# A change to a kernel

A Trainium2 kernel in Tile for eight cores. Each change is traced through the code before it is run; then its result is given, and at the end why.

## The inputs

From the reference program:

~~~python
D_MODEL = 1024
BATCH = 1
SEQ = 512
DEPTH = 2
RW_HEADS = 8
RW_HEAD_DIM = 64
RW_WIDTH = RW_HEADS * RW_HEAD_DIM
RW_DECAY_RANK = 64
RW_ICLR_RANK = 64
RW_GATE_RANK = 160
RW_GN_EPS = 64e-5
RW_PROJ = 3 * RW_WIDTH + RW_DECAY_RANK + RW_ICLR_RANK + RW_GATE_RANK
SC_WIDTH = 512
SC_CONV = 3
SC_PROJ = 3 * SC_WIDTH
AB_PROJ = RW_PROJ + SC_PROJ
AB_OUT_IN = RW_WIDTH + SC_WIDTH
DIL_PATTERNS = ((128, 1), (512, 4), (2048, 16))
N_GROUPS = 3
DIL_HEADS = 8
DIL_HEAD_DIM = 64
DIL_WIDTH = DIL_HEADS * DIL_HEAD_DIM
DIL_PROJ = N_GROUPS * 3 * DIL_WIDTH
BLOCK = 128
N_BUCKETS = 32
MAX_DISTANCE = 2048
D_FF = 4 * D_MODEL
N_EVEN = (DEPTH + 1) // 2
N_ODD = DEPTH // 2
DEEPNORM_ALPHA = (2 * DEPTH) ** 0.25
DEEPNORM_BETA = (8 * DEPTH) ** -0.25
LN_EPS = 1e-5
kernel_name = 'hybrid_rwkv7_shortconv_dilated_attn_trunk'
_drawn_inputs = setup_float32
def setup_float32(seed: int = 0) -> dict:
    key = jax.random.key(0)
    ks = iter(jax.random.split(key, 32))
    D = D_MODEL
    def nrm(shape, s):
        return s * jax.random.normal(next(ks), shape, jnp.float32)
    return {
        'x': nrm((BATCH, SEQ, D), 1.0),
        'c': nrm((BATCH, D), 1.0),
        'ada_w': nrm((DEPTH, D, 6 * D), 0.1 * D ** -0.5),
        'ada_b': nrm((DEPTH, 6 * D), 0.01),
        'ln_g': 1.0 + nrm((DEPTH, 2, D), 0.02),
        'ln_b': nrm((DEPTH, 2, D), 0.02),
        'ab_w_in': nrm((N_EVEN, D, AB_PROJ), D ** -0.5),
        'rw_mu': jax.random.uniform(next(ks), (N_EVEN, RW_PROJ), jnp.float32),
        'rw_w0': -2.0 + nrm((N_EVEN, RW_WIDTH), 1.0),
        'rw_w_up': nrm((N_EVEN, RW_DECAY_RANK, RW_WIDTH), RW_DECAY_RANK ** -0.5),
        'rw_a0': nrm((N_EVEN, RW_WIDTH), 0.5),
        'rw_a_up': nrm((N_EVEN, RW_ICLR_RANK, RW_WIDTH), RW_ICLR_RANK ** -0.5),
        'rw_g_up': nrm((N_EVEN, RW_GATE_RANK, RW_WIDTH), RW_GATE_RANK ** -0.5),
        'rw_k_k': 0.85 + nrm((N_EVEN, RW_WIDTH), 0.05),
        'rw_k_a': 1.0 + nrm((N_EVEN, RW_WIDTH), 0.05),
        'rw_r_k': nrm((N_EVEN, RW_HEADS, RW_HEAD_DIM), 0.1),
        'rw_lnx_g': 1.0 + nrm((N_EVEN, RW_WIDTH), 0.02),
        'rw_lnx_b': nrm((N_EVEN, RW_WIDTH), 0.02),
        'sc_conv_w': nrm((N_EVEN, SC_CONV, SC_WIDTH), SC_CONV ** -0.5),
        'ab_w_out': nrm((N_EVEN, AB_OUT_IN, D), DEEPNORM_BETA * AB_OUT_IN ** -0.5),
        'dil_w_qkv': nrm((N_ODD, D, DIL_PROJ), D ** -0.5),
        'dil_w_out': nrm((N_ODD, DIL_WIDTH, D), DEEPNORM_BETA * DIL_WIDTH ** -0.5),
        'rel_bias': nrm((N_BUCKETS, N_GROUPS * DIL_HEADS), 0.5),
        'mlp_w1': nrm((DEPTH, D, D_FF), D ** -0.5),
        'mlp_w2': nrm((DEPTH, D_FF, D), DEEPNORM_BETA * D_FF ** -0.5),
    }
def setup_float32(seed=0):
    import zlib
    import numpy as np
    out = dict(_drawn_inputs(seed))
    spreads = {}
    factors = {'ada_b': 4.023,
     'rw_w_up': 4.352,
     'rw_k_k': 123.112,
     'rw_k_a': 6.986,
     'rw_lnx_g': 77.726,
     'rw_lnx_b': 79.554}
    for name, (base, spread) in spreads.items():
        noise = np.random.default_rng([zlib.crc32(name.encode()), seed]).standard_normal(out[name].shape)
        drawn = base * np.exp(spread * noise) if base else spread * noise
        out[name] = jnp.asarray(drawn.astype(out[name].dtype))
    for name, factor in factors.items():
        out[name] = (out[name] * factor).astype(out[name].dtype)
    return out
def setup_inputs():
    return {k: jnp.asarray(v).astype(jnp.bfloat16) for k, v in setup_float32(0).items()}
~~~

## The kernel

This version passes the check below. Parts that the changes do not touch are left out, as marked.

~~~python
import math
from contextlib import ExitStack
import numpy as np
import ml_dtypes
import concourse.bass as bass
from concourse import mybir
from concourse.kernels.custom_comms.mesh import tile_mesh_allgather_device, tile_mesh_alltoall_device
F32 = mybir.dt.float32
BF = mybir.dt.bfloat16
U16 = mybir.dt.uint16
ALU = mybir.AluOpType
ACT = mybir.ActivationFunctionType
AX = mybir.AxisListType
GROUPS = [list(range(8))]
W8 = ("core_a", "core_b", "hbm")
ALPHA = 4.0 ** 0.25
LN_EPS = 1e-5
# ... lines 18 to 65 left out
def kernel(tc, ins, outs):
    nc = tc.nc
    PE, V, S, G, SY = nc.tensor, nc.vector, nc.scalar, nc.gpsimd, nc.sync
# ... lines 69 to 83 left out
    with ExitStack() as stack:
# ... lines 85 to 88 left out
        def T(shape, dt, name, tag=None, bufs=None):
            return pool[0].tile(shape, dt, name=name, tag=tag or name, bufs=bufs)
        def P(shape, dt, name):
            return sb.tile(shape, dt, name=name)
        def PS(name, dt=F32):
            return psp.tile([128, 512 if dt == F32 else 1024], dt, name=name, tag="ps")
        def mm(out, lhsT, rhs, start=True, stop=True):
            return PE.matmul(out, lhsT, rhs, start=start, stop=stop, skip_group_check=True)
# ... lines 97 to 109 left out
        SY.dma_start(out=ccol[:], in_=ins["c"][0].rearrange("(p a) -> p a", a=1))
        cb = P([128, 448], BF, "cb")
        S.dma_start(out=cb[:, 0:128], in_=c_bf[:, 0:128])
        ident, anti = cb[:, 0:128], cb[:, 128:256]
        bdones, bdC = cb[:, 256:384], cb[:, 384:448]
        ada1 = T([128, 2048], BF, "ada1")
        SY.dma_start(out=ada1[:], in_=ins["ada_w"][0, :, 0:2048])
        adab_r = T([96, 128], BF, "adab_r")
        SY.dma_start(out=adab_r[:], in_=ins["ada_b"][:, :].flatten().rearrange("(a p) -> a p", p=128))
# ... lines 119 to 121 left out
        S.dma_start(out=cb[:, 128:448], in_=c_bf[:, 128:448])
# ... lines 123 to 130 left out
        G.dma_start(out=vrow[3:5, :], in_=rmu[0, 1536:1792].rearrange("(a p) -> a p", p=128))
        G.dma_start(out=vrow[5:6, 0:32], in_=rmu[:, 1792:1824])
        for j, n in enumerate(("rw_w0", "rw_a0", "rw_k_k", "rw_k_a")):
            o_, i_ = dup(vrow[6 + j:7 + j, :], ins[n][:, :])
# ... lines 135 to 138 left out
        epsc = P([128, 4], F32, "epsc")
# ... lines 140 to 145 left out
        ones = P([128, 128], BF, "ones")
# ... lines 147 to 166 left out
        def behind(dma, inst):
            tc.add_manual_dep(
                dma.ins, inst.ins.name,
                mybir.DependencyInfo(mybir.DependencyClass.Sync, mybir.DependencyReason.DATA),
                reason="bulk loads follow the exchange",
            )
        w_lr = T([128, 8, 288], BF, "w_lr")
        wA = T([128, 8, 3, 128], BF, "wA")
        behind(SY.dma_start(out=w_lr[:, 0:4], in_=win[:, 0:4, 1536:1824]), gate1)
        SY.dma_start(out=w_lr[:, 4:8], in_=win[:, 4:8, 1536:1824])
        wup = T([128, 64], BF, "wup")
        SY.dma_start(out=wup[0:64, :], in_=ins["rw_w_up"][0])
        SY.dma_start(out=wup[64:128, :], in_=ins["rw_a_up"][0])
# ... lines 180 to 183 left out
        SY.dma_start(out=mk[:], in_=c_mk[:, :, :])
        vrow2 = T([8, 128], BF, "vrow2")
        G.memset(vrow2[:], 0.0)
        for j, src in enumerate((ins["rw_r_k"][0], ins["rw_lnx_g"][:, :], ins["rw_lnx_b"][:, :])):
            o_, i_ = dup(vrow2[j:j + 1, :], src)
            SY.dma_start(out=o_, in_=i_)
        SY.dma_start(out=vrow2[3:6, 64:128], in_=ins["sc_conv_w"][0])
        gup = T([128, 2, 64], BF, "gup")
        SY.dma_start(out=gup[:, 0, :], in_=ins["rw_g_up"][0, 0:128, :])
        SY.dma_start(out=gup[0:32, 1, :], in_=ins["rw_g_up"][0, 128:160, :])
        ada2 = T([128, 4096], BF, "ada2")
        SY.dma_start(out=ada2[:], in_=ins["ada_w"][0, :, 2048:6144])
        ada3 = T([128, 6144], BF, "ada3")
        SY.dma_start(out=ada3[:], in_=ins["ada_w"][1, :, :])
        lnr = P([64, 128], BF, "lnr")
        SY.dma_start(out=lnr[0:32, :], in_=ins["ln_g"][:, :, :].flatten().rearrange("(a p) -> a p", p=128))
        SY.dma_start(out=lnr[32:64, :], in_=ins["ln_b"][:, :, :].flatten().rearrange("(a p) -> a p", p=128))
        xo = T([64, 1024], BF, "xo")
        SY.dma_start(out=xo[:], in_=ins["x"][0, bass.ds(pid * 64, 64), :])
# ... lines 203 to 205 left out
        SY.dma_start(out=oh[:], in_=c_oh[:, :])
# ... lines 207 to 211 left out
        wout = P([128, 8, 1024], BF, "wout")
# ... lines 213 to 229 left out
        adab = P([128, 96], F32, "adab")
# ... lines 231 to 233 left out
        mod0 = P([128, 48], F32, "mod0")
        mod1 = P([128, 48], F32, "mod1")
# ... lines 236 to 283 left out
        def fill(n=None):
            for _ in range(len(fillers) if n is None else min(n, len(fillers))):
                fillers.pop(0)()
# ... lines 287 to 379 left out
        def prod(name, h, lhs, rhs, add=None, eng=None):
# ... lines 381 to 447 left out
        for h in R2:
            N8[h] = prod("N8", h, N4T[h], N4[h], eng=1)
# ... lines 450 to 453 left out
        for h in R2:
# ... lines 455 to 458 left out
            pks.append(pk[:].rearrange("p (c a t) -> p c a t", c=2, a=2))
        V.copy_predicated(AakT[0], mb(4), pks[0][:, :, 0, :])
        for h in R2:
            DT[h] = prod("DT", h, N8[h], D3T[h], D3T[h], eng=h)
# ... lines 463 to 465 left out
        ptk = [PS("p_tok", BF) for _ in R2]
        for h in R2:
            for c in range(2):
                cs = slice(c * 128, (c + 1) * 128)
                for j, src in enumerate((hp(AR, h)[:, c, 0, :], hp(Bt, h)[:, cs], hp(Kt, h)[:, cs])):
                    PE.transpose(ptk[h][:, (c * 3 + j) * 64:(c * 3 + j + 1) * 64], src, ident[HV[h][0]:HV[h][1], HV[h][0]:HV[h][1]])
        pvv = [ptk[h][:, 0:384].rearrange("p (c j d) -> p c j d", c=2, j=3) for h in R2]
        fill(2)
        for h in R2:
            Q[h] = prod("Q", h, DT[h], No[h])
            QT[h] = prod("QT", h, No[h], DT[h], eng=1)
        pvt = [PS("p_vt") for _ in R2]
# ... lines 478 to 480 left out
        for h in R2:
            S.copy(tok[h][:, :, 1:3, :], pvv[h][:, :, 1:3, :])
            V.tensor_copy(tok[h][:, :, 0, :], pvt[h][:, 0:128].rearrange("p (c d) -> p c d", c=2))
            V.tensor_copy(RHS[h][:, :, 0:64], pvv[h][:, :, 0, :])
        fill(1)
        for h in R2:
            Q2[h] = prod("Q2", h, QT[h], Q[h])
            Q2T[h] = prod("Q2T", h, Q[h], QT[h], eng=1)
# ... lines 489 to 492 left out
        fill()
        for h in R2:
            gateb = V.tensor_copy(RHS[h][:, :, 64:128], pav[:, h * 128:(h + 1) * 128].rearrange("p (c v) -> p c v", c=2))
        G.tensor_add(mgx[0:32, 1:512], mgx[0:32, 1:512], tgx[:, 0:511])
        for h in R2:
            X0[h] = prod("X0", h, DT[h], RHS[h], eng=h)
        p_m2 = PS("p_m2")
        parts = [(ada2, m, m) for m in range(32)] + [(ada3, m, 32 + m) for m in range(48)]
        for w_, m, o_ in parts:
            fillers.append(lambda w_=w_, m=m, o_=o_: mm(p_m2[:, o_:o_ + 1], w_[:, m * 128:(m + 1) * 128], cT[:]))
        mg0 = mixa(p_g0, 128, 4, "g0")
        tg0 = T([128, 512], BF, "shift_g0")
        S.activation(tg0[:], p_g0[:], ACT.Identity, scale=vec[:, 4:5])
        G.tensor_add(mg0[:, 1:512], mg0[:, 1:512], tg0[:, 0:511])
        fill(16)
        for h in R2:
# ... lines 509 to 514 stand in the diff
        sg0 = sigm(gs0[:], ge0[:], mg0[:], 128)
        sg1[0]()
        sg1[1]()
        pm = PS("p_m")
        ph = PS("p_h")
        py = PS("p_y")
        mm(ph[0:64, 0:256], zrow[:, 0:64], zrow[:, 0:256], True, False)
        mm(py[:, 0:256], zrow[:, 0:128], zrow[:, 0:256], True, False)
        for h in R2:
            X2[h] = prod("X2", h, Q2T[h], X1[h], X1[h], eng=h)
        for c in range(4):
            h, cc = divmod(c, 2)
            mm(ph[0:64, c * 64:(c + 1) * 64], tok[h][:, cc, 2, :], tok[h][:, cc, 0, :], False, False)
            mm(py[HV[h][0]:HV[h][1], cc * 128:(cc + 1) * 128], tok[h][:, cc, 0, :], ArkT[h][:, cc, :], False, False)
# ... lines 529 to 533 left out
        for h in R2:
            X3[h] = prod("X3", h, Q4T[h], X2[h], X2[h], eng=h)
# ... lines 536 to 538 left out
        hh_, b_, c_ = mrh[64:128, :], mkb[64:128, :], mvc[64:128, :]
        cvf = T([128, 4, 512], F32, "cvf")
        zc, t0, t1 = cvf[64:128, 0, :], cvf[64:128, 1, :], cvf[64:128, 2, :]
        with tc.high_priority(400):
            G.tensor_mul(zc, c_, hh_)
            G.tensor_scalar_mul(t0, zc, vec[64:128, 21:22])
            G.tensor_scalar_mul(t1[:, 1:512], zc[:, 0:511], vec[64:128, 20:21])
            G.tensor_add(t0[:, 1:512], t0[:, 1:512], t1[:, 1:512])
            G.tensor_scalar_mul(t1[:, 2:512], zc[:, 0:510], vec[64:128, 19:20])
            G.tensor_add(t0[:, 2:512], t0[:, 2:512], t1[:, 2:512])
            ycat = T([128, 8, 64], BF, "ycat")
            G.tensor_mul(ycat[64:128].rearrange("p s t -> p (s t)"), t0, b_)
        w1, w2 = [None, None], [None, None]
        def load_mlp(l, alloc, g_):
            w1[l] = alloc([128, 8, 512], BF, f"w1_{l}")
            d = SY.dma_start(out=w1[l][:], in_=ins["mlp_w1"][l].rearrange("(k p) n -> p k n", p=128))
            behind(d, g_)
            w2[l] = alloc([128, 4, 1024], BF, f"w2_{l}")
            d = SY.dma_start(out=w2[l][:], in_=ins["mlp_w2"][l].rearrange("(k p) n -> p k n", p=128))
            behind(d, g_)
        load_mlp(0, P, gateb)
# ... lines 560 to 562 left out
        pq = [PS("p_q") for _ in R2]
# ... lines 564 to 569 left out
        def trans(c):
            m_ = pm[0:64, c * 64:(c + 1) * 64]
            mm(m_, xw(c), tok[c // 2][:, c % 2, 1, :], True, False)
            mm(m_, ident[0:64, 0:64], ident[0:64, 0:64], False, True)
        def query(c):
            h, cc = divmod(c, 2)
            q_ = pq[h][0:64, cc * 128:(cc + 1) * 128]
            mm(q_, xw(c), ArbT[h][:, cc, :], True, False)
            mm(q_, ident[HV[h][0]:HV[h][1], HV[h][0]:HV[h][1]], hp(AR, h)[:, cc, 1, :], False, True)
        def yout(c, lhs, rhs, stop):
            h, cc = divmod(c, 2)
            mm(py[HV[h][0]:HV[h][1], cc * 128:(cc + 1) * 128], lhs, rhs, False, stop)
# ... lines 582 to 587 left out
        V.scalar_tensor_tensor(gd[:, 1:2], Lx[0:64, 256:257], Lx[0:64, 192:193], lsh[:, 0:1], ALU.subtract, ALU.add)
        V.tensor_sub(gd[:, 2:3], lsh[:, 1:2], lsh[:, 0:1])
        S.activation(gc[:], gd[:], ACT.Exp, scale=-CDEC)
# ... lines 591 to 594 left out
        S.copy(MT[:, 1:3, :], pm[0:64, 64:192].rearrange("p (c k) -> p c k", c=2))
# ... lines 596 to 598 left out
        S.copy(QyT[:, 0, 128:256], pq[0][0:64, 128:256])
# ... lines 600 to 602 left out
        S.copy(QyT[:, 1, :], pq[1][0:64, 0:256])
# ... lines 604 to 608 left out
        sg1[2]()
        for f_ in sg0:
            f_()
        fill(20)
# ... lines 613 to 622 stand in the diff
        V.tensor_copy(lnc[:], p[:, 0:64])
        for a_ in (16, 32, 40, 56, 64, 80, 88):
            V.tensor_scalar_add(adab[:, a_:a_ + 8], adab[:, a_:a_ + 8], 1.0)
        aff = []
        for n_ in range(4):
            t = P([128, 4, 8], F32, f"aff_{n_}")
            g_, b_ = lnc[:, n_ * 8:n_ * 8 + 8], lnc[:, 32 + n_ * 8:40 + n_ * 8]
            V.tensor_scalar_mul(t[:, 2, :], g_, ALPHA)
            V.tensor_scalar_mul(t[:, 3, :], b_, ALPHA)
            if n_ == 3:
# ... lines 633 to 638 stand in the diff
            hs = slice(h * 256, (h + 1) * 256)
            mm(pg[lo:hi, 256:512], gup[:, 0, :], gs0[:, hs], True, False)
            mm(pg[lo:hi, 256:512], gup[0:32, 1, :], gs1[:, hs], False, True)
        gate = T([128, 256], F32, "gate")
        V.tensor_copy(gate[:], pg[:, 256:512])
        pe2 = PS("p_e2")
        mm(pe2[:, 0:256], bdones, ysq[:])
        p = PS("p_xo", BF)
        for k in range(8):
# ... lines 648 to 653 stand in the diff
        S.mul(xa[:].rearrange("p k t -> p (k t)"), p_xo[:, 0:512], ALPHA)
        gy = T([128, 256], F32, "gy")
        V.scalar_tensor_tensor(gy[:], py[:, 0:256], vec[:, 17:18], gate[:], ALU.mult, ALU.mult)
        gbon = T([128, 256], F32, "gbon")
        V.scalar_tensor_tensor(gbon[:], bon[:], vec[:, 18:19], gate[:], ALU.add, ALU.mult)
        V.tensor_mul(gy[:], gy[:], gvr[:])
        for h, (lo, hi) in enumerate(HV):
# ... lines 661 to 677 stand in the diff
        phase.close()
        pool[0] = stack.enter_context(tc.sbuf_pool(name="post", bufs=1, reuse_waits="tile"))
        wq = T([128, 8, 9, 64], BF, "wq")
        wqv = ins["dil_w_qkv"][0].rearrange("(k p) n -> p k n", p=128)
# ... lines 682 to 729 stand in the diff
                po = PS("p_o")
                for j in range(2):
                    n = 2 * q + j
                    for r in range(8):
                        mm(po[:, j * 64:(j + 1) * 64], w[0:kp, r, n * 128:(n + 1) * 128], src[0:kp, r, :], r == 0, r == 7)
                for j in range(2):
                    n = 2 * q + j
# ... lines 737 to 796 stand in the diff
                    pys[n] = PS("p_y2")
                for k in ks:
                    mm(pys[n][:], w2[l][:, k, n * 128:(n + 1) * 128], hT[:, k, :], k == 0, k == 3)
            def evac(n):
                q, j = divmod(n, 2)
                o, i_ = yss[q][:, :, j, :], pys[n][:].rearrange("p (s t) -> p s t", s=8)
                sc = mod[:, 40 + n:41 + n]
                if n == 7:
                    S.activation(o[:, 0:5], i_[:, 0:5], ACT.Copy, scale=sc)
                    V.tensor_scalar_mul(o[:, 5:8], i_[:, 5:8], sc)
                elif j:
                    S.activation(o, i_, ACT.Copy, scale=sc)
                else:
                    V.tensor_scalar_mul(o, i_, sc)
# ... lines 811 to 859 stand in the diff
            offs = ((0, 383), (383, 255), (638, 255))
            for g, (o_, n_) in enumerate(offs):
                p = PS("p_hv")
                mm(p[0:1, 0:n_], rb33[:, g:g + 1], oh[:, o_:o_ + n_])
                V.tensor_copy(hvs[:, o_:o_ + n_], p[0:1, 0:n_])
                SY.dma_start(out=hv[g:g + 1, 0:n_], in_=hvs[:, o_:o_ + n_])
            hva = hv[:, :]
            for j, (g, o_) in enumerate(((0, 0), (0, 128), (1, 0), (2, 0))):
# ... lines 868 to 907 stand in the diff
            (0, 0, ((0, 0), (1, 1), (2, 2), (3, 3))),
            (0, 1, ((1, 0), (2, 1), (3, 2))),
            (1, 2, ((0, 0), (1, 1), (2, 2), (3, 3))),
            (2, 3, ((0, 0), (1, 1), (2, 2), (3, 3))),
# ... lines 912 to 917 left out
        vtk = T([128, 12, 128], BF, "vtk")
        G.memset(vtk[:, :, 64:128], 1.0)
        def score(si):
            g, hk, prs = SETS[si]
            n = len(prs)
            p = PS("p_s")
            mm(p[:, 0:n * 128].rearrange("p (b t) -> p b t", b=n), H[:, hk, :], anti.unsqueeze(1).to_broadcast([128, n, 128]), True, False)
            for j, (qb, kb) in enumerate(prs):
                mm(p[:, j * 128:(j + 1) * 128], blk_(f"q{g}", qb), blk_(f"k{g}", kb), False, j == n - 1)
            V.reduce_max(mx[:, si, 4 - n:4], p[:, 0:n * 128].rearrange("p (b t) -> p b t", b=n), AX.X)
        def row(g):
# ... lines 929 to 931 left out
            dv = perm(prow[g][0:1, :], g)
            for b in range(4):
                rhs = ident.rearrange("p (l r) -> p l r", r=4) if g == 2 else ident
                mm(dv[:, b], mxb[:, si, b:b + 1], rhs)
        ptt = {}
        def score_t(si):
            g, hk, prs = SETS[si]
            n = len(prs)
            p = PS("p_t")
            ptt[si] = p
            mm(p[:, 0:n * 128].rearrange("p (b t) -> p b t", b=n), anti, H[:, hk, :].unsqueeze(1).to_broadcast([128, n, 128]), True, False)
            for j, (qb, kb) in enumerate(prs):
                mm(p[:, j * 128:(j + 1) * 128], blk_(f"k{g}", kb), blk_(f"q{g}", qb), False, False)
        pt = {}
        def expo(si):
# ... lines 947 to 949 left out
            mv = perm(nM[:], g)
            if g == 2:
                mm(p[:, 0:512].rearrange("p (m l r) -> p m l r", m=4, r=4), ones[0:1, :], mv, False, True)
            else:
# ... lines 954 to 967 stand in the diff
            for j, (qb, kb) in enumerate(prs):
                pb_ = pt[si][:, j * 128:(j + 1) * 128]
# ... lines 970 to 1021 stand in the diff
            hs = slice(h * 256, (h + 1) * 256)
# ... lines 1023 to 1033 stand in the diff
        for hf in range(2):
            pf = PS("p_f", BF)
            for j in range(4):
                PE.transpose(pf[0:64, j * 128:(j + 1) * 128], u[:, 4 * hf + j, :], ident)
            if hf:
                S.copy(fin[hf][:], pf[0:64, 0:512])
            else:
                V.tensor_copy(fin[hf][:], pf[0:64, 0:512])
            send(hf, fg[hf][:], fin[hf][:], "repeat", "R p f -> S p R f")
        wait(0)
        wait(1)
        done()
        sched.__exit__(None, None, None)
        o = outs[0][0] if len(outs[0].shape) == 3 else outs[0]
        for hf in range(2):
            (SY if hf else S).dma_start(
                out=o[:, hf * 512:(hf + 1) * 512].rearrange("(r t) n -> t r n", r=8), in_=fg[hf][:]
            )
~~~

## The check

Each version is built for the chip and then run in the instruction-level simulator with its race detector on. The run must end, and the outputs must be finite and agree with the reference within bounds. A version can fail by a data race, a semaphore race, a deadlock, NaN or inf, wrong values, a read of memory that it has not written, or a refusal by the build. The simulator fills memory that was never written with NaN and refuses most reads of bytes that still belong to an earlier tile. Tile gives a tile its slot at its first write; tiles of one tag take their slots in the order in which the code first writes them, while other ready work may be reordered; a deadlock over slots is found when the kernel is built. The race detector takes semaphore waits and drains, with what follows from them, as order. Queue order serves between TensorE's matmuls and transposes, except in the row-tile case below; on another engine it does not order a compute instruction's write after an earlier compute instruction's read, whatever the distance. It also counts as data races, when nothing orders them, two engines on one PSUM bank and 32-partition quadrant, reads included; two matmuls from different row tiles of one tiling mode into one bank and quadrant; and two Pool instructions in which different Q7 cores both read or both write the same 16 partitions, the cores being counted from each operand's start partition. A wait on an engine's compute instruction covers its earlier compute instructions. Most reads of SBUF or PSUM bytes last written under another tensor's name are refused, padding included.

## Change 1, to the kernel above

~~~diff
--- before.py
+++ after.py
@@ -509,6 +509,11 @@
             Q4T[h] = prod("Q4T", h, Q2[h], Q2T[h], eng=1)
         for h in R2:
             X1[h] = prod("X1", h, QT[h], X0[h], X0[h], eng=h)
+        fill(16)
+        ms2 = P([128, 80], F32, "ms2")
+        V.tensor_copy(ms2[:, 0:32], p_m2[:, 0:32])
+        mg2 = P([128, 8, 32], F32, "mg2")
+        tile_mesh_allgather_device(tc, mg2[:], ms2[:, 0:32], "R p f -> S p R f", replica_groups=GROUPS)
         rk = T([128, 256], BF, "rk")
         V.scalar_tensor_tensor(rk[:], rS[:], vec[:, 16:17], kh[:], ALU.mult, ALU.mult)
         sg1 = sigm(gs1[:], ge1[:], mgx[0:32, :], 32)
@@ -613,10 +618,9 @@
         for c in (1, 2, 3):
             yout(c, Zs[:, c, :], QyT[:, c // 2, c % 2 * 128:(c % 2 + 1) * 128], True)
         fill()
-        ms2 = P([128, 80], F32, "ms2")
-        V.tensor_copy(ms2[:], p_m2[:, 0:80])
-        mg2 = P([128, 8, 80], F32, "mg2")
-        tile_mesh_allgather_device(tc, mg2[:], ms2[:], "R p f -> S p R f", replica_groups=GROUPS)
+        V.tensor_copy(ms2[:, 32:80], p_m2[:, 32:80])
+        mg3 = P([128, 8, 48], F32, "mg3")
+        tile_mesh_allgather_device(tc, mg3[:], ms2[:, 32:80], "R p f -> S p R f", replica_groups=GROUPS)
         p = PS("p_ln", BF)
         PE.transpose(p[:, 0:64], lnr[:], ident[0:64, 0:64])
         lnc = P([128, 64], F32, "lnc")
@@ -633,6 +637,42 @@
                 V.tensor_copy(t[:, 0, :], g_)
                 V.tensor_copy(t[:, 1, :], b_)
             aff.append(t)
+        def mod_in(mod_, mg, n_, a_):
+            V.reduce_sum(mod_, mg[:].rearrange("p r f -> p f r"), AX.X)
+            V.tensor_add(mod_, mod_, adab[:, a_:a_ + n_])
+        abk = [P([128, 8, 2], BF, f"abk{n_}") for n_ in range(3)]
+        def affine(n_, mod_, sc, sh):
+            t = aff[n_]
+            g_, b_ = lnc[:, n_ * 8:n_ * 8 + 8], lnc[:, 32 + n_ * 8:40 + n_ * 8]
+            V.tensor_mul(t[:, 0, :], g_, mod_[:, sc * 8:sc * 8 + 8])
+            V.tensor_mul(t[:, 1, :], b_, mod_[:, sc * 8:sc * 8 + 8])
+            V.tensor_add(t[:, 1, :], t[:, 1, :], mod_[:, sh * 8:sh * 8 + 8])
+            V.tensor_scalar_mul(abk[n_][:, :, 0], t[:, 0, :], -1.0)
+            V.tensor_copy(abk[n_][:, :, 1], t[:, 1, :])
+        mod_in(mod0[:, 16:48], mg2, 32, 16)
+        affine(0, mod0, 4, 3)
+        ccol_ = [P([128, 4, 128], BF, "cc0"), P([128, 5, 128], BF, "cc1")]
+        for t in ccol_:
+            G.memset(t[:], 0.0)
+        crow = [P([128, 512], BF, "crow0"), P([128, 576], BF, "crow1")]
+        def shift_rows(n_, wide, blk_w):
+            nb = 5 if wide else 4
+            cc, out_ = ccol_[wide], crow[wide]
+            p = PS("p_cor")
+            for m in range(nb):
+                for k in range(8):
+                    w_ = blk_w(k, m)
+                    mm(p[0:w_.shape[-1], 2 * m:2 * m + 2], w_, abk[n_][:, k, :], k == 0, k == 7)
+            cv = cc[:].rearrange("p m (a b) -> p m a b", a=2)[:, :, :, 0]
+            V.tensor_copy(cv[:, 0:4], p[:, 0:8].rearrange("p (m a) -> p m a", a=2))
+            if wide:
+                V.tensor_copy(cv[0:64, 4], p[0:64, 8:10])
+            p = PS("p_crt", BF)
+            for m in range(nb):
+                n = 64 if m == 4 else 128
+                PE.transpose(p[:, m * 128:m * 128 + n], cc[0:n, m, :], ident[0:n, 0:n])
+            S.copy(out_[:], p[:, 0:out_.shape[-1]])
+            return out_
         ysq = T([128, 256], BF, "ysq")
         S.activation(ysq[:], py[:, 0:256], ACT.Square)
         for h, (lo, hi) in enumerate(HV):
@@ -648,6 +688,8 @@
             PE.transpose(p[:, k * 64:(k + 1) * 64], xo[:, k * 128:(k + 1) * 128], ident[0:64, 0:64])
         xa = P([128, 8, 64], BF, "xa0")
         p_xo = p
+        zmov = P([128, 512], BF, "zmov")
+        G.memset(zmov[:], 0.0)
         gvr = T([128, 256], F32, "gvr")
         S.activation(gvr[:], pe2[:, 0:256], ACT.Ln, bias=epsc[:, 1:2], scale=1.0 / 64.0)
         S.activation(gvr[:], gvr[:], ACT.Exp, scale=-0.5)
@@ -661,17 +703,7 @@
             V.tensor_add(
                 ycat[0:64, 4 * h:4 * h + 4, :].rearrange("p s t -> p (s t)"), gy[lo:hi, :], gbon[lo:hi, :]
             )
-        def mod_in(mod_, lo, n_, a_):
-            V.reduce_sum(mod_, mg2[:, :, lo:lo + n_].rearrange("p r f -> p f r"), AX.X)
-            V.tensor_add(mod_, mod_, adab[:, a_:a_ + n_])
-        def affine(n_, mod_, sc, sh):
-            t = aff[n_]
-            g_, b_ = lnc[:, n_ * 8:n_ * 8 + 8], lnc[:, 32 + n_ * 8:40 + n_ * 8]
-            V.tensor_mul(t[:, 0, :], g_, mod_[:, sc * 8:sc * 8 + 8])
-            V.tensor_mul(t[:, 1, :], b_, mod_[:, sc * 8:sc * 8 + 8])
-            V.tensor_add(t[:, 1, :], t[:, 1, :], mod_[:, sh * 8:sh * 8 + 8])
-        mod_in(mod0[:, 16:48], 0, 32, 16)
-        affine(0, mod0, 4, 3)
+        corr0 = shift_rows(0, 0, lambda k, m: w1[0][:, k, m * 128:(m + 1) * 128])
         sched.__exit__(None, None, None)
         yR = P([128, 8, 64], BF, "yR")
         tile_mesh_alltoall_device(tc, yR[:], ycat[:], replica_groups=GROUPS)
@@ -682,48 +714,94 @@
         dwo = T([64, 8, 1024], BF, "dwo")
         sched = tc.manual_schedule(engines={ENG.PE, ENG.Activation, ENG.DVE})
         sched.__enter__()
-        zmov = T([128, 512], BF, "zmov")
-        G.memset(zmov[:], 0.0)
         def warm(n):
             p = PS("p_warm")
             for _ in range(n):
                 mm(p[:], onesD[:], zmov[:])
         def stat(st, rsq, k):
             mm(st[:, 0:128], onesD[:], rsq[:, k].rearrange("p a t -> p (a t)"), k == 0, k == 7)
-        def layer_norm(st, rsq, idx, nwarm):
-            warm(nwarm)
-            ms = T([128, 64], F32, f"ln_m{idx}")
+        def own_norm(rsq, ms, rs, idx):
+            d = T([128, 8, 64], BF, f"ln_d{idx}", "ln_d")
+            V.tensor_sub(d[:], rsq[:, :, 0, :], ms[:].unsqueeze(1).to_broadcast([128, 8, 64]))
+            z = T([128, 8, 64], BF, f"ln_z{idx}", "ln_z")
+            return d, z
+        def affine_to(o, z, af, j, ks):
+            for k in ks:
+                if k % 2:
+                    S.activation(o[:, k, :], z[:, k, :], ACT.Identity, bias=af[:, j + 1, k:k + 1], scale=af[:, j, k:k + 1])
+                else:
+                    V.tensor_scalar(o[:, k, :], z[:, k, :], af[:, j, k:k + 1], af[:, j + 1, k:k + 1], ALU.mult, ALU.add)
+        def moments(st, epsv, idx):
+            msq = T([128, 64], F32, f"ln_q{idx}", "ln_q")
+            S.activation(msq[:], st[:, 0:64], ACT.Square)
+            vr = T([128, 64], F32, f"ln_v{idx}", "ln_v", 2)
+            V.tensor_sub(vr[:], st[:, 64:128], msq[:])
+            if epsv is None:
+                V.tensor_scalar(vr[:], vr[:], 0.0, LN_EPS, ALU.max, ALU.add)
+            else:
+                V.scalar_tensor_tensor(vr[:], vr[:], 0.0, epsv[:], ALU.max, ALU.add)
+            lv = T([128, 64], F32, f"ln_l{idx}", "ln_l")
+            S.activation(lv[:], vr[:], ACT.Ln)
+            ms = T([128, 64], F32, f"ln_m{idx}", "ln_m")
             V.tensor_copy(ms[:], st[:, 0:64])
-            vr = T([128, 64], F32, f"ln_v{idx}")
-            V.scalar_tensor_tensor(vr[:], ms[:], -1.0, ms[:], ALU.mult, ALU.mult)
-            V.tensor_add(vr[:], vr[:], st[:, 64:128])
-            V.tensor_scalar_max(vr[:], vr[:], 0.0)
-            rs = T([128, 64], BF, f"ln_r{idx}")
-            S.activation(vr[:], vr[:], ACT.Ln, bias=epsc[:, 0:1])
-            S.activation(rs[:], vr[:], ACT.Exp, scale=-0.5)
-            d = T([128, 8, 64], BF, f"ln_d{idx}")
-            V.tensor_sub(d[:], rsq[:, :, 0, :], ms[:].unsqueeze(1).to_broadcast([128, 8, 64]))
-            z = T([128, 8, 64], BF, f"ln_z{idx}")
-            u = T([128, 8, 64], BF, f"ln_u{idx}")
-            xa = T([128, 8, 64], BF, f"xa{idx + 1}") if idx < 3 else None
-            V.tensor_mul(z[:, 0:2], d[:, 0:2], rs[:].unsqueeze(1).to_broadcast([128, 2, 64]))
-            af = aff[idx]
-            def aff_v(o, k, j):
-                V.tensor_scalar(o[:, k, :], z[:, k, :], af[:, j, k:k + 1], af[:, j + 1, k:k + 1], ALU.mult, ALU.add)
-            def aff_s(o, k, j):
-                S.activation(o[:, k, :], z[:, k, :], ACT.Identity, bias=af[:, j + 1, k:k + 1], scale=af[:, j, k:k + 1])
-            aff_v(u, 0, 0)
-            aff_s(u, 1, 0)
-            V.tensor_mul(z[:, 2:8], d[:, 2:8], rs[:].unsqueeze(1).to_broadcast([128, 6, 64]))
-            for k in (2, 4, 6):
-                aff_v(u, k, 0)
-                aff_s(u, k + 1, 0)
-            if xa is not None:
-                for k in (0, 2, 4, 6):
-                    aff_v(xa, k, 2)
-                    aff_s(xa, k + 1, 2)
-            return u, xa
+            return ms, vr, lv
+        def exchange(n, shared):
+            cm = tc.collective(replica_groups=GROUPS, shared_outs=shared, sems=n)
+            cc = cm.__enter__()
+            incs = {}
+            def send(q, o_, i_, kind, pat):
+                incs[q] = cc.remote_dma_broadcast_einops(o_, i_, remote_sem=cc.sems[q], **{kind: pat})
+            def wait(q):
+                cc.wait_inc(cc.sems[q], incs[q], acquire=[shared[q]])
+            return send, wait, lambda: cm.__exit__(None, None, None)
+        class Next:
+            def __init__(self, idx, base, scaled):
+                self.idx, self.base, self.scaled = idx, base, scaled
+                self.gs = [T([128, 8, 2, 64], BF, f"ug{idx}_{q}", f"ug{q}", 2) for q in range(4)]
+                self.svg = T([128, 8, 64], BF, f"svg{idx}", "svg", 2)
+                self.shared = [g_[:] for g_ in self.gs] + [self.svg[:]]
+                if scaled:
+                    self.fg = T([128, 8, 64], BF, f"fgt{idx}", "fgt")
+                    self.shared.append(self.fg[:])
+                self.ra = T([128, 8, 64], BF, f"ra{idx}", "ra", 2)
+                self.sv = T([128, 64], BF, f"sv{idx}", "sv", 2)
+            def link(self, send, wait, done):
+                self.send, self.wait, self.done = send, wait, done
+            def piece(self, q, src):
+                a_ = aff[self.idx][:, 0, 2 * q:2 * q + 2].unsqueeze(2).to_broadcast([128, 2, 64])
+                V.tensor_mul(self.ra[:, 2 * q:2 * q + 2], src, a_)
+                self.send(self.base + q, self.gs[q][:], self.ra[:, 2 * q:2 * q + 2], "repeat", "R p f t -> S p R f t")
+            def ug(self, k):
+                return self.gs[k // 2][:, :, k % 2, :]
+            def close(self, st, rsq, epsv):
+                idx, b_ = self.idx, self.base
+                for q in range(4):
+                    self.wait(b_ + q)
+                ms, vr, lv = moments(st, epsv, idx)
+                V.tensor_copy(self.sv[0:64, :], ms[0:64, :])
+                S.activation(self.sv[64:128, :], lv[64:128, :], ACT.Exp, scale=0.5)
+                self.send(b_ + 4, self.svg[:], self.sv[:], "repeat", "R p f -> S p R f")
+                rs = T([128, 64], BF, f"ln_r{idx}", "ln_r", 2)
+                S.activation(rs[:], lv[:], ACT.Exp, scale=-0.5)
+                if self.scaled:
+                    self.send(b_ + 5, self.fg[:], rs[:], "repeat", "R p f -> S p R f")
+                    self.wait(b_ + 5)
+                self.wait(b_ + 4)
+                self.done()
+                d, z = own_norm(rsq, ms, rs, idx)
+                V.tensor_mul(z[:], d[:], rs[:].unsqueeze(1).to_broadcast([128, 8, 64]))
+                xa = T([128, 8, 64], BF, f"xa{idx + 1}")
+                affine_to(xa, z, aff[idx], 2, range(8))
+                if self.scaled:
+                    return xa, None
+                xs = T([128, 8, 64], BF, f"xs{idx}", "xs")
+                V.tensor_mul(xs[:], xa[:], vr[:].unsqueeze(1).to_broadcast([128, 8, 64]))
+                ev_ = T([128, 64], F32, f"epsv{idx}", "epsv")
+                V.scalar_tensor_tensor(ev_[:], vr[:], LN_EPS, vr[:], ALU.mult, ALU.mult)
+                return xs, ev_
         def out_proj(src, w, kp, mod, idx, xa):
+            nx = Next(idx, 0, False)
+            nx.link(*exchange(len(nx.shared), nx.shared))
             rsq = T([128, 8, 2, 64], BF, f"rsq{idx}", "rsq", 2)
             st = PS("p_st")
             for q in range(4):
@@ -737,60 +815,53 @@
                     V.scalar_tensor_tensor(
                         rsq[:, n, 0, :], po[:, j * 64:(j + 1) * 64], mod[:, 16 + n:17 + n], xa[:, n, :], ALU.mult, ALU.add
                     )
+                nx.piece(q, rsq[:, 2 * q:2 * q + 2, 0, :])
                 S.activation(rsq[:, 2 * q:2 * q + 2, 1, :], rsq[:, 2 * q:2 * q + 2, 0, :], ACT.Square)
                 if q:
                     stat(st, rsq, 2 * q - 2)
                     stat(st, rsq, 2 * q - 1)
-            stat(st, rsq, 6)
-            stat(st, rsq, 7)
-            return layer_norm(st, rsq, idx, 11)
-        def exchange(n, shared):
-            cm = tc.collective(replica_groups=GROUPS, shared_outs=shared, sems=n)
-            cc = cm.__enter__()
-            incs = {}
-            def send(q, o_, i_, kind, pat):
-                incs[q] = cc.remote_dma_broadcast_einops(o_, i_, remote_sem=cc.sems[q], **{kind: pat})
-            def wait(q):
-                cc.wait_inc(cc.sems[q], incs[q], acquire=[shared[q]])
-            return send, wait, lambda: cm.__exit__(None, None, None)
-        def gather(u, idx):
-            gs = [T([128, 8, 2, 64], BF, f"ug{idx}_{q}", f"ug{q}", 2) for q in range(4)]
-            send, wait, done = exchange(4, [g_[:] for g_ in gs])
-            for q in range(4):
-                send(q, gs[q][:], u[:, 2 * q:2 * q + 2, :], "repeat", "R p f t -> S p R f t")
-                if q:
-                    wait(q - 1)
-            wait(3)
-            done()
-            return lambda k: gs[k // 2][:, :, k % 2, :]
-        def mlp(u, xa, l, mod, idx, beside=None):
-            ug = gather(u, idx)
+            def tail():
+                stat(st, rsq, 6)
+                stat(st, rsq, 7)
+                return nx.close(st, rsq, None)
+            return nx, tail
+        def mlp(nx, tail, l, mod, idx, corr, beside=None, after=None):
+            ug = nx.ug
             hps = [PS("p_h1") for _ in range(4)]
             def fc1(m, k):
-                return mm(hps[m][:].rearrange("p (r t) -> p r t", r=8), w1[l][:, k, m * 128:(m + 1) * 128], ug(k), k == 0, k == 7)
+                return mm(hps[m][:].rearrange("p (r t) -> p r t", r=8), w1[l][:, k, m * 128:(m + 1) * 128], ug(k), k == 0, False)
             hT = T([128, 4, 512], BF, f"hT{idx}", "hT")
             hr = T([128, 4, 512], BF, f"hr{idx}", "hr")
-            def act(m):
+            def piece(q, ms_):
+                for m in ms_:
+                    for k in (2 * q, 2 * q + 1):
+                        g_ = fc1(m, k)
+                return g_
+            piece(0, range(4))
+            xs, epsv = tail()
+            piece(1, range(4))
+            g_ = piece(2, range(4))
+            if beside:
+                beside(g_)
+            for m in range(4):
+                piece(3, (m,))
+                mm(hps[m][:], corr[:, m * 128:(m + 1) * 128], nx.svg[:].rearrange("p r t -> p (r t)"), False, True)
                 S.activation(hr[:, m, :], hps[m][:], ACT.Relu)
                 V.tensor_mul(hT[:, m, :], hr[:, m, :], hr[:, m, :])
-            for k in range(8):
-                for m in (0, 1):
-                    g_ = fc1(m, k)
-            if beside:
-                beside(g_)
-            for m in (0, 1):
-                act(m)
-            for m in (2, 3):
-                for k in range(8):
-                    fc1(m, k)
-                act(m)
             rsq = T([128, 8, 2, 64], BF, f"rsq{idx}", "rsq", 2)
             pr = PS("p_r")
             st = PS("p_st")
-            mm(pr[:], ident, xa[:].rearrange("p k t -> p (k t)"), True, False)
+            mm(pr[:], ident, xs[:].rearrange("p k t -> p (k t)"), True, False)
             yss = [T([128, 8, 2, 64], BF, f"ys{idx}_{q}", f"ys{q}") for q in range(4)]
             yrs = [T([128, 8, 2, 64], BF, f"yr{idx}_{q}", f"yr{q}") for q in range(4)]
-            send, wait, done = exchange(4, [t[:] for t in yrs])
+            shared = [t[:] for t in yrs]
+            nn = None
+            if after:
+                nn = Next(idx, 4, True)
+                shared = shared + nn.shared
+            send, wait, done = exchange(len(shared), shared)
+            if nn:
+                nn.link(send, wait, done)
             pys = {}
             def fc2(n, ks):
                 if n not in pys:
@@ -811,49 +882,69 @@
                 if j:
                     send(q, yrs[q][:], yss[q][:], "rearrange", "R p S f t -> S p R f t")
             def fold(q):
+                wait(q)
                 sl = pr[:, q * 128:(q + 1) * 128]
                 for r in range(8):
                     mm(sl, ident, yrs[q][:, r].rearrange("p f t -> p (f t)"), False, r == 7)
                 slv = sl.rearrange("p (f t) -> p f t", f=2)
-                V.tensor_copy(rsq[:, 2 * q:2 * q + 2, 0, :], slv)
-                S.activation(rsq[:, 2 * q:2 * q + 2, 1, :], slv, ACT.Square)
+                rq = rsq[:, 2 * q:2 * q + 2]
+                if nn:
+                    nn.piece(q, slv)
+                    S.copy(rq[:, :, 0, :], slv)
+                else:
+                    V.tensor_copy(rq[:, :, 0, :], slv)
+                S.activation(rq[:, :, 1, :], slv, ACT.Square)
             fc2(0, (0, 1, 2))
             fc2(1, (0, 1, 2))
             fc2(0, (3,))
             evac(0)
             fc2(1, (3,))
             evac(1)
-            for n in range(2, 6):
+            for n in range(2, 5):
                 fc2(n, range(4))
                 evac(n)
-                if n == 3:
-                    wait(0)
-            wait(1)
             fold(0)
+            fc2(5, range(4))
+            evac(5)
             fc2(6, range(4))
             evac(6)
+            fold(1)
             fc2(7, range(4))
             evac(7)
-            fold(1)
-            wait(2)
-            wait(3)
-            done()
             stat(st, rsq, 0)
             stat(st, rsq, 1)
-            fold(2)
             stat(st, rsq, 2)
             stat(st, rsq, 3)
-            warm(3)
+            fold(2)
+            if after:
+                after(0, nn)
+            else:
+                warm(4)
             stat(st, rsq, 4)
             stat(st, rsq, 5)
             fold(3)
+            if after:
+                after(1, nn)
             stat(st, rsq, 6)
             stat(st, rsq, 7)
-            return layer_norm(st, rsq, idx, 11 if idx < 3 else 0)
-        u, xa = out_proj(yR, wout, 128, mod0, 0, xa)
+            if nn:
+                xa, _ = nn.close(st, rsq, epsv)
+                return nn, xa
+            done()
+            ms, vr, lv = moments(st, epsv, idx)
+            rs = T([128, 64], BF, f"ln_r{idx}", "ln_r", 2)
+            S.activation(rs[:], lv[:], ACT.Exp, scale=-0.5)
+            d, z = own_norm(rsq, ms, rs, idx)
+            u = T([128, 8, 64], BF, f"ln_u{idx}")
+            V.tensor_mul(z[:, 0:2], d[:, 0:2], rs[:].unsqueeze(1).to_broadcast([128, 2, 64]))
+            affine_to(u, z, aff[idx], 0, (0, 1))
+            V.tensor_mul(z[:, 2:8], d[:, 2:8], rs[:].unsqueeze(1).to_broadcast([128, 6, 64]))
+            affine_to(u, z, aff[idx], 0, range(2, 8))
+            return u, None
+        nx, tail = out_proj(yR, wout, 128, mod0, 0, xa)
         H = P([128, 4, 128], BF, "Hank")
         def load_qkv(g_):
-            mod_in(mod1[:], 32, 48, 48)
+            mod_in(mod1[:], mg3, 48, 48)
             affine(1, mod1, 1, 0)
             affine(2, mod1, 4, 3)
             hvs = P([1, 893], BF, "hvs")
@@ -868,40 +959,59 @@
                 SY.dma_start(out=H[:, j, :], in_=bass.AP(hva.tensor, hva.offset + g * 512 + o_, [(1, 128), (1, 128)]))
             for j in range(9):
                 behind(SY.dma_start(out=wq[:, :, j, :], in_=wqv[:, :, bass.ds(pid * 64 + j * 512, 64)]), g_)
-        u, xa = mlp(u, xa, 0, mod0, 1, load_qkv)
-        ug = gather(u, 2)
+            behind(SY.dma_start(out=dwo[:], in_=ins["dil_w_out"][0].rearrange("(r p) n -> p r n", p=64)), g_)
+            load_mlp(1, T, g_)
         SL = {"q0": (0, 0), "q1": (0, 1), "k0": (1, 0), "k1": (1, 1), "q2": (2, 0), "v0": (2, 1), "k2": (3, 0), "v1": (3, 1), "v2": (4, 0)}
         names = [["q0", "q1"], ["k0", "k1"], ["q2", "v0"], ["k2", "v1"], ["v2"]]
+        qkv = T([128, 5, 512], BF, "qkv")
+        col = {"q": 0, "k": 1, "v": 2}
+        pts = {}
+        qk = {n: qkv[hf * 64:hf * 64 + 64, j, :] for n, (j, hf) in SL.items()}
+        corq = [None]
+        def proj(nn, j, q):
+            if j not in pts:
+                pts[j] = PS("p_qkv")
+            for k in (2 * q, 2 * q + 1):
+                for hf, n in enumerate(names[j]):
+                    w_ = wq[:, k, int(n[1]) * 3 + col[n[0]], :]
+                    l_ = mm(pts[j][hf * 64:hf * 64 + 64, :].rearrange("p (r t) -> p r t", r=8), w_, nn.ug(k), k == 0, False)
+            return l_
+        def shift(nn, j):
+            for hf, n in enumerate(names[j]):
+                i_ = int(n[1]) * 3 + col[n[0]]
+                mm(pts[j][hf * 64:hf * 64 + 64, :], corq[0][:, i_ * 64:(i_ + 1) * 64], nn.svg[:].rearrange("p r t -> p (r t)"), False, True)
+        def after(step, nn):
+            if step == 0:
+                for j in range(5):
+                    proj(nn, j, 0)
+                corq[0] = shift_rows(1, 1, lambda k, m: wq[:, k, :, :].rearrange("p a d -> p (a d)")[:, m * 128:min(m * 128 + 128, 576)])
+            else:
+                for j in range(4):
+                    proj(nn, j, 1)
+        nx, xa = mlp(nx, tail, 0, mod0, 1, corr0, load_qkv, after)
+        fg = nx.fg[:].rearrange("p r t -> p (r t)")
         def perm(ap, g):
             if g == 0:
                 return ap.rearrange("p (b t) -> p b t", b=4)
             if g == 1:
                 return ap.rearrange("p (l r) -> p r l", r=4)
             return ap.rearrange("p (l m r) -> p m l r", m=4, r=4)
-        qkv = T([128, 5, 512], BF, "qkv")
-        col = {"q": 0, "k": 1, "v": 2}
-        pts = {}
-        qk = {n: qkv[hf * 64:hf * 64 + 64, j, :] for n, (j, hf) in SL.items()}
-        def proj(j, ks):
-            if j not in pts:
-                pts[j] = PS("p_qkv")
-            for k in ks:
-                for hf, n in enumerate(names[j]):
-                    w_ = wq[:, k, int(n[1]) * 3 + col[n[0]], :]
-                    l_ = mm(pts[j][hf * 64:hf * 64 + 64, :].rearrange("p (r t) -> p r t", r=8), w_, ug(k), k == 0, k == 7)
-            return l_
-        def take(n):
+        def slot(ap, g):
+            return ap.rearrange("p (m l r) -> p m l r", m=4, r=4) if g == 2 else ap.rearrange("p (b t) -> p b t", b=4)
+        def views(n):
             j, hf = SL[n]
             g = int(n[1])
-            src = perm(pts[j][hf * 64:hf * 64 + 64, :], g)
-            dst = qk[n]
-            dv = dst.rearrange("p (m l r) -> p m l r", m=4, r=4) if g == 2 else dst.rearrange("p (b t) -> p b t", b=4)
-            if n[0] == "q":
+            ps_ = slice(hf * 64, hf * 64 + 64)
+            return slot(qk[n], g), perm(pts[j][ps_, :], g), perm(fg[ps_, :], g)
+        def take(n):
+            dv, src, f_ = views(n)
+            if n == "q2":
                 S.mul(dv, src, 0.125)
-            elif n[0] == "k":
-                V.tensor_copy(dv, src)
+                V.tensor_mul(dv, dv, f_)
+            elif n[0] == "q":
+                V.scalar_tensor_tensor(dv, src, 0.125, f_, ALU.mult, ALU.mult)
             else:
-                S.copy(dv, src)
+                V.tensor_mul(dv, src, f_)
         def blk_(n, b):
             return qk[n][:, b * 128:(b + 1) * 128]
         SETS = (
@@ -954,14 +1064,18 @@
                 mm(p[:, 0:n * 128].rearrange("p (b t) -> p b t", b=n), ones[0:1, :], mv[:, 4 - n:4], False, True)
             pt[si] = T([128, 512], BF, f"pt{si}")
             S.activation(pt[si][:, 0:n * 128], p[:, 0:n * 128], ACT.Exp)
-        def tokmaj(gs_, eng):
+        def tokmaj(gs_):
             p = PS("p_vt", BF)
             for i_, g in enumerate(gs_):
                 hf = SL[f"v{g}"][1]
                 for b in range(4):
                     PE.transpose(p[:, (i_ * 4 + b) * 64:(i_ * 4 + b + 1) * 64], blk_(f"v{g}", b), ident[hf * 64:hf * 64 + 64, hf * 64:hf * 64 + 64])
             n = 4 * len(gs_)
-            eng(vtk[:, gs_[0] * 4:gs_[0] * 4 + n, 0:64], p[:, 0:n * 64].rearrange("p (a d) -> p a d", d=64))
+            o_, i_ = vtk[:, gs_[0] * 4:gs_[0] * 4 + n, 0:64], p[:, 0:n * 64].rearrange("p (a d) -> p a d", d=64)
+            if gs_[0] < 2:
+                V.tensor_mul(o_, i_, ftk[:, gs_[0] * 4:gs_[0] * 4 + n].unsqueeze(2).to_broadcast([128, n, 64]))
+            else:
+                V.tensor_copy(o_, i_)
         def weigh(si):
             g, hk, prs = SETS[si]
             ov = perm(po[:, :], g)
@@ -970,52 +1084,63 @@
                 if g == 2:
                     pb_ = pb_.rearrange("p (l r) -> p l r", r=4)
                 mm(ov[:, qb], vtk[:, g * 4 + kb, :], pb_, False, si == 3)
-        for k in range(8):
-            proj(0, (k,))
-            proj(1, (k,))
+        for q in (2, 3):
+            for j in (0, 1):
+                proj(nx, j, q)
+        for j in (0, 1):
+            shift(nx, j)
         take("q0")
         take("k0")
+        for q in (2, 3):
+            for j in (2, 3):
+                proj(nx, j, q)
+        shift(nx, 2)
+        shift(nx, 3)
+        for n in ("v0", "v1"):
+            dv, src, _ = views(n)
+            S.copy(dv, src)
+        score(0)
         take("q1")
         take("k1")
-        proj(2, range(8))
-        score(0)
         score(1)
         V.tensor_max(mx[:, 0, 1:4], mx[:, 0, 1:4], mx[:, 1, 1:4])
-        take("q2")
-        take("v0")
-        o_last = proj(3, range(8))
-        score(2)
-        take("k2")
-        take("v1")
         score_t(0)
         score_t(1)
+        take("q2")
+        take("k2")
+        score(2)
         row(0)
         S.mul(nr[:], prow[0][0:1, :], -1.0)
+        score(3)
+        score_t(2)
+        score_t(3)
         row(1)
-        score(3)
         V.scalar_tensor_tensor(nr[:], prow[1][0:1, :], -1.0, nr[:], ALU.mult, ALU.min)
-        score_t(2)
         row(2)
-        proj(4, range(0, 4))
         V.scalar_tensor_tensor(nM[:], prow[2][0:1, :], -1.0, nr[:], ALU.mult, ALU.min)
-        score_t(3)
+        for q in range(1, 4):
+            o_last = proj(nx, 4, q)
+        shift(nx, 4)
+        ftk = T([128, 8], F32, "ftk")
+        pft = PS("p_ft")
+        for g in range(2):
+            fv = perm(fg[0:1, :], g)
+            for b in range(4):
+                mm(pft[:, g * 4 + b:g * 4 + b + 1], fv[:, b], ones[0:1, 0:1])
+        S.copy(ftk[:], pft[:, 0:8])
         expo(0)
         expo(1)
         expo(2)
         expo(3)
-        proj(4, range(4, 8))
-        tokmaj((0, 1), V.tensor_copy)
+        take("v2")
+        tokmaj((0, 1))
+        tokmaj((2,))
         po = PS("p_pv")
         mm(po[:, :], zrow[:, 0:128], zrow[:], True, False)
         weigh(0)
-        V.tensor_copy(qk["v2"].rearrange("p (m l r) -> p m l r", m=4, r=4), perm(pts[4][0:64, :], 2))
         weigh(1)
         weigh(2)
-        tokmaj((2,), V.tensor_copy)
         weigh(3)
-        d = SY.dma_start(out=dwo[:], in_=ins["dil_w_out"][0].rearrange("(r p) n -> p r n", p=64))
-        behind(d, o_last)
-        load_mlp(1, T, o_last)
         rd = T([64, 512], F32, "rd")
         oT = T([64, 8, 64], BF, "oT")
         for h in range(2):
@@ -1023,11 +1148,12 @@
             S.activation(rd[:, hs], po[64:128, hs], ACT.Ln)
             S.activation(rd[:, hs], rd[:, hs], ACT.Exp, scale=-1.0)
             V.tensor_mul(oT[:].rearrange("p s t -> p (s t)")[:, hs], po[0:64, hs], rd[:, hs])
-        warm(9)
+        corr1 = shift_rows(2, 0, lambda k, m: w1[1][:, k, m * 128:(m + 1) * 128])
+        warm(5)
         oR = T([64, 8, 64], BF, "oR")
         tile_mesh_alltoall_device(tc, oR[:], oT[:], replica_groups=GROUPS)
-        u, xa = out_proj(oR, dwo, 64, mod1, 2, xa)
-        u, xa = mlp(u, xa, 1, mod1, 3)
+        nx, tail = out_proj(oR, dwo, 64, mod1, 2, xa)
+        u, xa = mlp(nx, tail, 1, mod1, 3, corr1)
         fin = [T([64, 512], BF, f"fin{hf}") for hf in range(2)]
         fg = [T([64, 8, 512], BF, f"fg{hf}") for hf in range(2)]
         send, wait, done = exchange(2, [t[:] for t in fg])
~~~

### Trace

1. The hunks in order.
 - h1: after `X1`, `fill(16)`, `ms2[:, 0:32]` from `p_m2[:, 0:32]`, allgather into `mg2` [128,8,32].
 - h2: columns 32:80 go to `mg3` [128,8,48].
 - h3: `mod_in`, `abk`, `affine`, `ccol_`, `crow`, `shift_rows` (tag "ps": `p_cor`, `p_crt`).
 - h4, h5: `zmov` moves up; `corr0` is formed from `w1[0]`.
 - h6: `layer_norm` is replaced by `moments`, `own_norm`, `exchange` and `Next` (tags `ug0..3`, `svg`, `fgt`, `ra`, `sv`; semaphores base..base+5).
 - h7: `out_proj` opens the exchange and returns `tail`; `gather` is removed; `mlp` takes `nx, tail`.
 - h8: folds are interleaved with fc2, and `after(0)`, `after(1)` are called.
 - h9: qkv projection per piece, `shift`, `views`, `take`; `dwo` and layer 1 MLP loads move into `load_qkv`.
 - h10, h11: `ftk`, the attention order, `corr1`, the tail calls.

2. Are columns 0..31 of `p_m2` complete when `ms2[:, 0:32]` is copied? The printed `fill()` before `X0` empties the list, then 80 fillers are appended, `m = 0..31` of `ada2` first. `fill(16)` pops 0..15 and the new `fill(16)` pops 16..31, provided the left-out helper `mixa` adds none. Each filler is a start=True matmul. By the Trainium skill's PSUM page, first_mm clears the bits of the bank and not its data, so fillers 32..79 do not harm columns already written. The later copy of 32:80 follows `fill()`. VectorE against PE on one bank: Tile orders any such pair within a tensor. The counts agree.

3. `mod_in(mod0[:, 16:48], mg2, 32, 16)`: the view "p f r" is [128,32,8], reduced to 32. For `mg3`: 48 columns, `adab[:, 48:96]`. The `+1.0` adds on `adab` and the `lnc` copy stand earlier in the code. Shapes close.

4. `shift_rows(0, 0, ...)`: for m = 0, `p[0:128, 0:2]` over k = 0..7; for m = 3, columns 6:8. Each group ends before the next starts, so clearing bits between groups loses nothing. `cv` picks columns 0 and 64 of every 128-wide block; the rest is zero from `G.memset`. The transpose puts -aW on row 0 and bW on row 64. Wide: m = 4 has `min(640, 576)`, width 64, read as `p[0:64, 8:10]`, transposed from `cc[0:64, 4, :]` to columns 512:576. `p_crt` is a bf16 tile of 1024 columns; 576 are read and 576 written. `crow[0]` is rewritten for `corr1` after its layer 0 readers, and Tile holds that WAR.

5. Arithmetic of the deferred norm. `hps` = W(a x) - mean·aW + std·bW, where `svg` rows 0..63 hold the mean and 64..127 exp(0.5·lv); only rows 0 and 64 meet non-zero `corr`. That is the true pre-activation divided by rs. Squared, it carries a factor var+eps; `xs` carries `vr`, and `ev_` = vr·LN_EPS·vr is the matching epsilon. `take` multiplies q, k and v2 by `f_`; v0 and v1 are copied raw and scaled by `ftk` in `tokmaj`. The scaling is consistent.

6. PSUM slots, with one bank per "ps" tile, eight at most. At `after(0)`: `pr`, `st` and five `p_qkv` are seven; `p_cor` is the eighth. `p_cor` is freed by its VectorE copies, which come before the `p_crt` transposes that need them. `pys` 6 and 7 are evacuated before. Around `p_ft`: `pts[4]`, four `p_t`, at most one or two `prow`, `p_ft`. Within eight as printed.

7. Engine rules. `nn.piece` reads `slv` (PSUM) and `aff` (SBUF): one PSUM tensor. `moments` subtracts an SBUF `msq` from `st`. `take("q2")` has two SBUF inputs, both starting at partition 0. `pft` uses K = 1 from row 0 with 128 output partitions. No GpSimd operand lies in PSUM.

8. The removed waits. The old `gather` did `send(q)`, `wait(q - 1)`, `wait(3)`, `done()`, and only then returned the accessor that fc1 reads through. The waits for pieces now stand in one place, `close`: `for q in range(4): self.wait(b_ + q)`. `Next.piece` does `V.tensor_mul(self.ra...)` and `self.send(...)` and waits for nothing. Does every reader of `gs[q]` come after `close`?

9. Layer 0 `mlp`, first trip: `piece(0, range(4))` runs `fc1(m, 0)` and `fc1(m, 1)` for m = 0..3. Their moving operand is `ug(k)`, that is `self.gs[0][:, :, 0, :]` and `[:, :, 1, :]`, covering all eight source blocks r = 0..7. The next line is `xs, epsv = tail()`, whose `close` holds the first `wait(0)`. So eight matmuls read `gs[0]` before the wait that acquires it. Pieces 1, 2 and 3 come after `tail()` and are covered.

10. Might something else order that read? PE is under `manual_schedule`, so piece 0 is not moved behind the wait. The `stat(st, rsq, 6)` matmuls come after piece 0, not before. The local send concerns this core's own broadcast; seven of the eight blocks of `gs[0]` are written by other cores' DMAs. Only `cc.sems[0]` reaching its count tells of those. The skill's DMA page names the completion semaphore, at its full increment, as the ordering a kernel author has. Nothing printed supplies it earlier.

11. The same pattern in the fused exchange: `fold(q)` calls `wait(q)` for q = 0..3, the semaphores of `yrs`. The pieces of `nn` use 4..7. `after(0, nn)` calls `proj(nn, j, 0)` for j = 0..4, reading `nn.gs[0]`; `after(1, nn)` reads `nn.gs[1]` for j = 0..3. Both stand before `nn.close(st, rsq, epsv)`. So semaphores 4 and 5 are waited on only after those reads. Layer 1's `mlp(nx, tail, 1, ...)` repeats step 9.

12. What is met first? In step 9 the remote writes of `gs[0]` and the PE read have no order in either direction, on every schedule. If the data has not landed, the read meets unwritten bytes or bytes of a tile from the closed phase pool, which would be a refusal. Between send 0 and piece 0 lie most of the output projections for q = 1..3, so the data may be there or not. How the builder books a shared output before its acquire is not printed.

13. Remaining places: `corr0` and the `svg` reads come after `wait(b_ + 4)`; `fg` is read after `wait(b_ + 5)`; `load_qkv` forms `aff[1]` before `nn.piece` uses it. `exchange` contexts are closed before the next one opens. These close.

14. Weighing: the one certain fault is the read of `gs[0]` by fc1 before `wait(0)`, repeated for `nn.gs[0]` and `nn.gs[1]`. It is unordered with the peers' remote writes, so the forecast is a data race; an unwritten or stale read is the near alternative, if the matmul runs ahead of the data.

Verdict before the run: it fails with a data race (chance of passing: 12 in 100).

### Result

The version failed with a data race.

~~~text
concourse.bass_interp.WorkerRaceCondition: Worker process crashed during simulation: 1 (exit code 1), 2 (exit code 1), 3 (exit code 1), 4 (exit code 1), 5 (exit code 1), 6 (exit code 1), 7 (exit code 1)
Worker 1 raised bass_rust.RaceCondition: Multi-core race on ug0_0_1038: prior op issued by core 4, current op issued by core 0 (detected on core 0)
READ(ug0_0_1038) without proper synchronization with prior op WRITE(ug0_0_1038) that updates collective_4_88 to 2, but this READ only waited on collective_4_88 >= 0.
Prior Instruction I-1069 :  PL RemoteDMABroadcastHostgenTriggerAnt wait:S[monotonic_255]>=R[Pool_monotonic_255_cnt] out=[dt.bfloat16@ug0_0_1038_set:[[1024, 128], [1, 1024]]] in=[dt.bfloat16@ra0_1043_set:[[512, 128], [1, 128]]] contiguous_bytes=256 remote_sem=105 remote_sem_name=collective_4_88 local_sem_update=SyncUpdate(sync_type='semaphore', id=132, ant_name='DMAHOSTGEN1_88', update_mode='sem-add-imm', update_value=16, update_reg=None) src_stride_d=0 src_stride_i=262144 src_stride_j=0 dst_stride_s=256 dst_stride_i=262144 dst_stride_j=0 dim_i=128 dim_j=1 dst_shared=False cce=0 cce_dtype=0 rep [cut]
Current Instruction I-1151 :  PE Matmult wait:S[DMAHOSTGEN0_88]>=48 out=[dt.float32@p_h1_1145_set:[[512, 128], [1, 512]]] in=[dt.bfloat16@ug0_0_1038_set:[[1024, 128], [128, 8], [1, 64]], dt.bfloat16@w1_0_805_set:[[4096, 128], [1, 128]]] start_tensor_calc=True stop_tensor_calc=False tile_size=(128, 128) tile_position=(0, 0) ldweights=False  layer=timed_kernel
Prior Instruction Traceback:
File "kernel.py", line 944, in kernel
nx, tail = out_proj(yR, wout, 128, mod0, 0, xa)
File "kernel.py", line 818, in out_proj
nx.piece(q, rsq[:, 2 * q:2 * q + 2, 0, :])
File "kernel.py", line 773, in piece
self.send(self.base + q, self.gs[q][:], self.ra[:, 2 * q:2 * q + 2], "repeat", "R p f t -> S p R f t")
File "kernel.py", line 753, in send
~~~

## Trying a fix

Step 9's fault: PE Matmult I-1151 on core 0 reads `ug0_0_1038` having waited only for `collective_4_88 >= 0`, while core 4's broadcast I-1069 raises it to 2. Declaring each wait in `piece`, instead of `close`, also covers step 11's `nn.gs` reads and layer 1.

~~~diff
--- before.py
+++ after.py
@@ -772,10 +772,9 @@
                 V.tensor_mul(self.ra[:, 2 * q:2 * q + 2], src, a_)
                 self.send(self.base + q, self.gs[q][:], self.ra[:, 2 * q:2 * q + 2], "repeat", "R p f t -> S p R f t")
+                self.wait(self.base + q)
             def ug(self, k):
                 return self.gs[k // 2][:, :, k % 2, :]
             def close(self, st, rsq, epsv):
                 idx, b_ = self.idx, self.base
-                for q in range(4):
-                    self.wait(b_ + q)
                 ms, vr, lv = moments(st, epsv, idx)
                 V.tensor_copy(self.sv[0:64, :], ms[0:64, :])
~~~

`wait_inc`, as this kernel calls it, executes nothing, so declaring it after the send holds no engine; every later read of `gs[q]` then waits for all 16. Each slot is still announced once, before `done()`. Each core's send 0 precedes its first piece matmul, so no cycle between cores appears. The remaining risk is a second fault behind the first, in the PSUM order, the fused exchange of ten semaphores or the values; the traced counts and scaling close. Chance of passing: 77 in 100.

The patched version passed the check.

The patched version passed, so the reads of `gs` now wait for their counts; it was not run on a chip. The patch cures the fault and gives up nothing of the change: piece 0 still runs before `tail()`, and the reads of `gs` wait for the counts; the declaration itself holds no engine. Layer 1's reads and those of `nn.gs` are mended by the same line, which no run tested alone.

## Why change 1 failed

The rule is that `wait_inc`, as this kernel calls it, only declares a coming count: this core's later reads and writes of the acquired buffer wait for it, and earlier ones do not. It follows from how the tools treat the call. Before the change, `gather` declared all four waits before it returned the accessor that `fc1` reads through.

On a chip this harms as well, though not run: eight senders add 2 each, 16 in all, and the message shows a read that needs none of it. The DMA page says only the full increment means the data has landed, so a late peer leaves stale bytes in the product.

The trace in hindsight. The forecast was right. Steps 8 and 9 decided it, and both hold.

Two labels of step 1 are wrong. It puts `corr1` and the tail calls in h10 and h11, but they stand in a twelfth hunk that it does not list. It also has `out_proj` open the exchange in h7, but those lines stand at the end of h6. Step 10's remark on `manual_schedule` is beside the point: the wait executes nothing, so there is nothing for piece 0 to be moved behind, and what counts is the order of declaration and read in the code. Step 6 leans on a bank limit whose pool line is left out, and step 2 on `mixa` adding no filler.

The result settles step 12's doubt about how the builder books a shared output read before its acquire: it gives the read no wait on that count. Step 11's second place, `proj` on `nn.gs[0]` and `nn.gs[1]` before `nn.close`, is not what the message reports; in the patched version those reads come after waits declared in `piece`.

To carry over. When a receive is split into pieces and readers start early, check that each piece's `wait_inc` is declared before the first instruction that reads or rewrites its buffer, because it holds only later accesses.
